# A change to a kernel

A Trainium2 kernel in raw Bass. Each change is traced through the code before it is run; then its result is given, and at the end why.

## The inputs

From the reference program:

~~~python
D_MODEL = 2048
BATCH = 1
SEQ = 256
DEPTH = 2
DEC_BATCH = 8
DEC_SEQ = 1
PAST_LEN = 2048
PAGE_SIZE = 128
RW_HD = 64
RW_W = D_MODEL // 4
RW_HEADS = RW_W // RW_HD
RW_LORA_W = 64
RW_LORA_A = 64
RW_LORA_V = 32
RW_LORA_G = 128
RW_P = 3 * RW_W + RW_LORA_W + RW_LORA_A + RW_LORA_G
RW_GN_EPS = 64e-5
RET_V = 128
RET_QK = 64
RET_W = 3 * D_MODEL // 8
RET_HEADS = RET_W // RET_V
RET_P = 2 * RET_HEADS * RET_QK + 2 * RET_W
ML_V = 128
ML_QK = 64
ML_W = D_MODEL - RW_W - RET_W
ML_HEADS = ML_W // ML_V
ML_P = 2 * ML_HEADS * ML_QK + 2 * ML_W + 2 * ML_HEADS
ML_GATE_CAP = 15.0
MIX_W = RW_W + RET_W + ML_W
P_TOTAL = RW_P + RET_P + ML_P
D_FF = ((8 * D_MODEL + 3 * 256 - 1) // (3 * 256)) * 256
CHUNK = 128
ROPE_BASE = 10000.0
LN_EPS = 1e-5
NORM_EPS = 1e-6
ALPHA = (2 * DEPTH) ** 0.25
BETA = (8 * DEPTH) ** -0.25
kernel_name = 'hymba_rwkv7_retnet_mlstm_step'
~~~

The reference program's inputs, by name, type and shape:

~~~text
x_prompt: float32 [1, 256, 2048]
x_sample: float32 [8, 1, 2048]
state_rw_shift: float32 [2, 8, 2048]
state_rw_wkv: float32 [2, 8, 8, 64, 64]
state_ret: float32 [2, 8, 6, 64, 128]
state_ml_c: float32 [2, 8, 6, 64, 128]
state_ml_n: float32 [2, 8, 6, 64]
state_ml_m: float32 [2, 8, 6]
ln0_g: float32 [2048]
ln0_b: float32 [2048]
w_in: float32 [2, 2048, 6412]
rw_mu: float32 [2, 1792]
rw_w0: float32 [2, 512]
rw_w2: float32 [2, 64, 512]
rw_a0: float32 [2, 512]
rw_a2: float32 [2, 64, 512]
rw_g2: float32 [2, 128, 512]
rw_kk: float32 [2, 512]
rw_ka: float32 [2, 512]
rw_rk: float32 [2, 512]
rw_lnx_g: float32 [2, 512]
rw_lnx_b: float32 [2, 512]
rw_v0: float32 [1, 512]
rw_v1: float32 [1, 2048, 32]
rw_vmu: float32 [1, 32]
rw_v2: float32 [1, 32, 512]
ml_ib: float32 [2, 6]
ml_fb: float32 [2, 6]
ml_norm: float32 [2, 768]
w_out: float32 [2, 2048, 2048]
ln1_g: float32 [2, 2048]
ln1_b: float32 [2, 2048]
w_gate: float32 [2, 2048, 5632]
w_up: float32 [2, 2048, 5632]
w_down: float32 [2, 5632, 2048]
ln2_g: float32 [2, 2048]
ln2_b: float32 [2, 2048]
~~~

## The kernel

This version passes the check below. Parts that the changes do not touch are left out, as marked.

~~~python
import numpy as np
import concourse.bass as bass
from concourse import mybir
F32 = mybir.dt.float32
F32R = mybir.dt.float32r
ALU = mybir.AluOpType
ACT = mybir.ActivationFunctionType
AX = mybir.AxisListType
D = 2048
SEQ, NS = 256, 8
T = SEQ + NS
TW = T + NS
TX = TW + 2
XW = -(-TX // 16) * 16
DEPTH = 2
KB = D // 128
# ... lines 17 to 31 left out
GC = 512
RING = 4
# ... lines 34 to 41 left out
TAIL = 12
# ... lines 43 to 51 left out
def constants():
    f = np.float32
    p, q = np.arange(128)[:, None], np.arange(128)[None, :]
    ident = (p == q)
# ... lines 56 to 63 left out
    masks = np.concatenate([strict, incl, neg] + [diagonal(m) for m in [first] + levels], 1).astype(f)
# ... lines 65 to 79 left out
    sel = np.zeros((32 + RW_HEADS, AH + 4, 128), f)
# ... lines 81 to 86 left out
    sums = np.concatenate([np.zeros((128, AH - 1)), np.ones((128, 1)), np.zeros((128, 127 + RW_HEADS - 2)),
                           head[:, None] == np.arange(2)[None], np.zeros((128, 126))], 1).astype(f)
    same = np.zeros((128, NS), f)
# ... lines 90 to 92 left out
    return {'c_mod8': mod8, 'c_base': base, 'c_ident2': ident2, 'c_masks': masks, 'c_rot': rot, 'c_ret': ret, 'c_gam': gam,
            'c_sel': sel.reshape(32 + RW_HEADS, -1), 'c_sums': sums}
def build(nc, a, o):
    mm, tr = nc.tensor.matmul, nc.tensor.transpose
    ds = bass.ds
    here = [-(-nc.sbuf_base // 32) * 32]
    def put(name, shape, dt=F32):
        n = int(np.prod(shape[1:])) * 4
        t = nc.alloc_sbuf_tensor_at(name, shape, dt, offset=here[0])
        here[0] += -(-n // 32) * 32
        return t
    x_at = here[0]
    xh = put("x_hi", [128, KB, XW], F32R)
    xl = put("x_lo", [128, KB, XW], F32R)
    raw = put("w_raw", [128, RING, 2, GC])
    wh = put("w_hi", [128, RING, 2, GC], F32R)
    wl = put("w_lo", [128, RING, 2, GC], F32R)
# ... lines 110 to 114 left out
    masks = put("masks", [128, 3 * 128 + 7 * 64])
    strict_incl, incl, neg = masks[:, 0:256], masks[:, 128:256], masks[:, 256:384]
    dmask = lambda i: masks[:, 384 + 64 * i:448 + 64 * i]
# ... lines 118 to 126 left out
    ident, halves, ones = (base[:, i, :] for i in range(3))
    arena = -(-here[0] // 64) * 64
    def at(name, off, shape, dt=F32):
        assert arena + off + int(np.prod(shape[1:])) * 4 <= nc.sbuf_usable_end, name
        return nc.alloc_sbuf_tensor_at(name, shape, dt, offset=arena + off)
    BLK, BLW = T * 4, TW * 4
# ... lines 133 to 154 left out
    F_R = 2 * FB * HW * 4
    F_SG = F_R + KB * BLK
    F_GU = F_SG + 4 * BLK
# ... lines 158 to 161 left out
    sg = at("sig_gate", F_SG, [128, 4, T])
# ... lines 163 to 171 left out
    P_LN = small[0]
    assert F_END + 1024 <= P_LN
    ln_s = little("ln_sum", [128, T])
    ln_m = little("ln_stat", [128, T])
    parts = at("row_parts", P_LN + T * 4, [128, T], F32R)
    prm_rows = [at("params_rows_first", F_SG, [PRM_ROWS, 128]), at("params_rows_next", F_R, [PRM_ROWS, 128])]
    prm0_tok = at("params0_rows", F_SG + 512, [32, 128])
# ... lines 179 to 211 left out
    shift_toks = [at("shift_rows_first", P_RET, [NS, D]), at("shift_rows_next", F_R + 512, [NS, D])]
    shift_out = at("shift_out", O_H + 2 * BLK, [1 + NS, D])
# ... lines 214 to 252 left out
    over_x = lambda name, off, shape: nc.alloc_sbuf_tensor_at(name, shape, F32, offset=x_at + off)
    X_L = KB * XW * 4
    gains = over_x("y_gains", 0, [128, 2, D])
    gains_s = at("y_gains_sample", F_END, [128, 2, 128])
    Y = over_x("y_tokens", X_L, [128, 2, D])
    ysm = over_x("y_sample_rows", X_L + 8 * D, [128, 128])
    ysq_s = over_x("y_sample_squares", X_L + 8 * D + 512, [128, 128])
    gcol = over_x("y_gain_columns", 8 * D, [128, 2, 128])
    mod8 = at("same_sample", P_LN, [128, 128])
    rsm = at("y_sample_columns", P_LN + 512, [128, 128])
    ycol = at("y_columns", P_LN + T * 4, [128, 46, 2])
# ... lines 264 to 272 stand in the diff
    xsq = at("x_sample_squares", 8 * D + 512, [128, 128])
    xcol = at("x_columns", 8 * D + 1024, [128, 64])
    st6 = xcol[:, 0:48].rearrange("p (t k) -> p t k", t=2)
    mv = xcol[:, 48:52].rearrange("p (t k) -> p t k", t=2)
    sd = xcol[:, 52:54]
    xm1, xnm, xm2, xsd = (xcol[:, 54 + i:55 + i] for i in range(4))
    sel_raw = at("selectors_loaded", P_RW, [128, AH + 4, 128])
    ps = nc.alloc_psum_tensor("psum", [128, 8, 512], F32)
# ... lines 281 to 286 left out
    S = Names()
# ... lines 288 to 316 left out
    def over(ap, n):
        return ap.unsqueeze(2).to_broadcast([ap.shape[0], ap.shape[1], n])
    def each(ap, m):
        return ap.unsqueeze(1).to_broadcast([ap.shape[0], m, ap.shape[1]])
# ... lines 321 to 326 left out
    def each2(ap, m):
        return ap.unsqueeze(1).unsqueeze(1).to_broadcast([ap.shape[0], m, 2, ap.shape[1]])
# ... lines 329 to 348 left out
        before = l * sum(width(p) - 1 for p in range(OPEN, IN_GROUPS + 4)) + sum(width(p) - 1 for p in range(OPEN, pos))
# ... lines 350 to 383 left out
    class Parts:
# ... lines 385 to 397 left out
        def to(self, name):
# ... lines 399 to 401 left out
            following = self.names.index(name) + 1
# ... lines 403 to 405 left out
    with block:
        @block.sync
        def _(sp):
# ... lines 409 to 412 left out
            def load(s, j, src, k0, c0):
                free(s)
                sp.dma_start(raw[:, j % RING, :, :], src[:, k0:k0 + 2, ds(c0, GC)]).then_inc(raw_loaded[j % RING], 16)
# ... lines 416 to 418 left out
            for l in range(DEPTH):
# ... lines 420 to 427 left out
                for i in range(8 * IN_GROUPS):
                    s, group, k = slab0(l, 'in') + i, IN_ORDER[i // 8], 2 * (i % 8)
                    if group == TAIL:
                        free(s)
                        rj, c0 = raw[:, s % RING], TAIL * GC
                        sp.dma_start(rj[:, :, 0:262], win[:, k:k + 2, c0:c0 + 262]).then_inc(raw_loaded[s % RING], 16)
                        sp.dma_start(rj[:, :, 288:294], win[:, k:k + 2, c0 + 262:c0 + 268]).then_inc(tail_loaded[s % RING], 16)
                        if l:
                            sp.dma_start(rj[:, :, 320:352], v1[:, k:k + 2, :]).then_inc(tail_loaded[s % RING], 16)
                    else:
                        load(s, s, win, k, GC * group)
# ... lines 439 to 482 left out
                for part in ((2, 3, 4, 0, 1), (5, 6, 7)):
                    for g in range(4):
                        for j in part:
                            load(s, s, wo, 2 * j, g * GC)
# ... lines 487 to 519 left out
                with sp.Fori(1, FF_GROUPS) as it:
                    for j in range(16):
                        load(it * 16 + (slab0(l, 'up') + j), j, wg if j < 8 else wu, 2 * (j % 8), it * GC)
                wd = a['w_down'][l].rearrange("(k p) n -> p k n", p=128)
                if l + 1 < DEPTH:
                    with sp.Fori(0, 2) as it:
                        for j in range(2 * DOWN_SLABS):
                            load(it * (2 * DOWN_SLABS) + (slab0(l, 'down') + j), j, wd, 2 * (j % DOWN_SLABS),
                                 it * (2 * GC) + GC * (j // DOWN_SLABS))
                else:
                    for j in range(4 * DOWN_SLABS):
                        load(slab0(l, 'down') + j, j, wd, 2 * (j % DOWN_SLABS), GC * (j // DOWN_SLABS))
                        if j == 28:
                            sp.wait_ge(S.x_taken, 3)
                            sp.dma_start(mod8[:, :], a['c_mod8']).then_inc(S.start_loaded, 16)
# ... lines 535 to 541 stand in the diff
                    sp.dma_start(o['y_sample'][:, 0, :].rearrange("s (b c) -> b s c", c=128), ysm[:, :]).then_inc(S.y_stored, 16)
                t, c = i // 4, GC * (i % 4)
                sp.wait_ge(S.ln_folded, 2 * DEPTH + i + (2 if i == 7 else 1))
                sp.dma_start(o['y_prompt'][0, 128 * t:128 * t + 128, c:c + GC], Y[:, t, c:c + GC]).then_inc(S.y_stored, 16)
            sp.wait_ge(S.y_stored, 16 * 9)
            sp.wait_ge(S.shift_stored, 32 * DEPTH)
            sp.wait_ge(S.rw_stored, 16 * 4 * DEPTH)
            sp.wait_ge(S.state_stored, 16 * 5 * DEPTH)
            sp.wait_ge(S.ml_stored, 16 * 10 * DEPTH)
        @block.tensor
        def _(pe):
# ... lines 553 to 634 left out
            def to_rows(src, n, w, bank0, sem):
                for b in range(n):
                    last = tr(ps[0:w, bank0 + b // 4, 128 * (b % 4):128 * (b % 4) + 128], src(b), ident)
                last.then_inc(sem, 1)
            def turn_layer(l, bank, c0):
                pe.wait_ge(S.prm_loaded, 16 * (13 * (l + 1) + l))
                pr = PRM_ROWS if l else PRM_ROWS - 4
                tr(ps[:, bank, c0:c0 + pr], prm_rows[l][0:pr, :], ident[0:pr, 0:pr])
                pe.wait_ge(S.shift_loaded, 16 * (l + 1))
                for b in range(KB):
                    last = tr(ps[:, bank + 1, c0 + 8 * b:c0 + 8 * b + 8], shift_toks[l][:, 128 * b:128 * b + 128],
                              ident[0:NS, 0:NS])
# ... lines 647 to 660 left out
            def turn_rows(blk, bank0, n):
                for b in range(n):
                    bank = ps[:, bank0 + b // 2, 256 * (b % 2):256 * (b % 2) + 256]
                    for t in range(2):
                        last = tr(bank[:, 128 * t:128 * t + 128], x_tok[:, t, 128 * (blk + b):128 * (blk + b) + 128], ident)
# ... lines 666 to 668 left out
            tr(ps[:, 0, 0:32], prm0_tok[:, :], ident[0:32, 0:32]).then_inc(S.prm0_turned, 1)
# ... lines 670 to 677 left out
            tr(ps[:, 1, 128:256], xs[:, :], ident).then_inc(S.x_turned, 1)
# ... lines 679 to 681 left out
            def attention(l, ml, n, bg):
# ... lines 683 to 686 left out
                for c in range(NCH):
# ... lines 688 to 692 left out
                    else:
                        pe.wait_ge(S.a_prepared, n + 1)
                        pe.wait_ge(S.bank_free, freed(l, IN_GROUPS - 1 if ml else IN_ORDER.index(6)))
                    for p in range(AP_):
                        tr(ps[:, 4, 128 * p:128 * p + 128], kw[:, p, CH * c:CH * c + CH], ident)
                    for h in range(AH):
                        last = tr(ps[:, 5 + h // 4, 128 * (h % 4):128 * (h % 4) + 128],
                                  vT(h)[:, CH * c:CH * c + CH], ident)
# ... lines 701 to 793 left out
            for l in range(DEPTH):
# ... lines 795 to 1001 left out
                for c in range(NCH):
                    tr(ps[:, 7, 8 * c:8 * c + AH], row(0)[:, CH * c:CH * c + CH], ident[0:AH, 0:AH])
# ... lines 1004 to 1017 left out
                tr(ps[0:AP_ * NS + AP_, 7, 0:128], mnf[:, :], ident).then_inc(S.state_turned, 1)
# ... lines 1019 to 1046 left out
            def turn(blk, bank0, n=4):
                for b in range(n):
                    for t in range(2):
                        last = tr(ps[:, bank0 + t, 128 * b:128 * b + 128], R[:, blk + b, 128 * t:128 * t + 128], ident)
                return last
            for j in range(YB):
# ... lines 1053 to 1055 left out
                if j in (30, 50, 74):
                    pe.wait_ge(S.evacuated, g0 + g)
                    last = turn(4 * (g - 1), 4 * ((g - 1) % 2))
                    if g == 3:
                        for i, name in enumerate(('ln2_g', 'ln2_b')):
                            last = tr(ps[:, 2, 128 * i:128 * i + 128], gcol[:, i, :], ident)
                    last.then_inc(S.y_turned, 1)
                if j in (2 * DOWN_SLABS, 3 * DOWN_SLABS):
                    pe.wait_ge(S.y_rows, g - 1)
                product(s + j, j, g0 + g, 2 * (j % DOWN_SLABS), FB - 1, hh, hl, T, setat=4 * (g % 2))
            pe.wait_ge(S.y_rows, 3)
            for n in range(4):
# ... lines 1068 to 1076 left out
                        mm(out, w0, hl[:, k, 0:T], start=False, stop=False)
                        last = mm(out, w0, hh[:, k, 0:T], start=False, stop=(k == FB - 1))
                last.then_inc(S.slab_used, 1)
                if n:
                    pe.wait_ge(S.ln_scaled, 10 * DEPTH + n)
                    if n == 3:
                        pe.wait_ge(S.y_rows, 4)
                    turn(11 + n, 2 * ((n - 1) % 2), 1).then_inc(S.y_turned, 1)
# ... lines 1085 to 1099 stand in the diff
            shifted(1)
            pe.wait_ge(S.ln_scaled, 10 * DEPTH + 5)
            tr(ps[:, 0, 128:256], rsm[:, :], ident).then_inc(S.y_turned, 1)
            shifted(2)
            shifted(3)
            for i, x in enumerate((sm1, sm2)):
                pe.wait_ge(S.ln_sum, 2 * DEPTH + 2 + i)
                mm(ps[:, 1, 128 + i:129 + i], mod8[:, :], x, start=True, stop=True).then_inc(S.ln_sum_all, 1)
# ... lines 1108 to 1110 left out
        def _(act):
            own = Own(act, S.act_steps)
            A = nc.scalar.activation
            def hi4(s0):
                for j in range(RING):
# ... lines 1116 to 1118 left out
                    A(wh[:, j, :, :], raw[:, j, :, :], ACT.Copy).then_inc(S.hi_ready, 1)
# ... lines 1120 to 1122 left out
            def hi1(s, turn=None):
# ... lines 1124 to 1127 left out
                A(wh[:, s % RING, :, :], raw[:, s % RING, :, :], ACT.Copy).then_inc(S.hi_ready, 1)
            def hi_in(l, i):
                turn = i // 4 - 2 * IN_ORDER.index(TAIL) if i < 8 * IN_GROUPS and IN_ORDER[i // 8] == TAIL else None
# ... lines 1131 to 1133 left out
            def behind(l, pos, plan_):
                def one(i):
                    at_, group = pos + i // 8, IN_ORDER[pos + i // 8]
                    for n in range(width(at_) if i % 8 == 7 else 0):
# ... lines 1138 to 1141 left out
                        if group < 3:
                            A(px[:, 4 * group + n, :], ps[:, n, 0:TW], ACT.Copy).then_inc(S.bank_free, 1)
                        elif group < 8:
                            A(pret[:, 4 * group - 14 + n, :], ps[:, n, 0:T], ACT.Copy).then_inc(S.bank_free, 1)
                        elif group == TAIL:
                            A(ptail[:, n, :], ps[:, n, 0:TW], ACT.Copy).then_inc(S.bank_free, 1)
                        else:
                            if group == 8 and n == 0:
                                act.wait_ge(S.a_done, 3 * l + 1)
                            A(pml[:, 4 * (group - 8) + n, :], ps[:, n, 0:T], ACT.Copy).then_inc(S.bank_free, 1)
# ... lines 1152 to 1154 left out
            act.dma_start(x_tok[:, 0:2, 0:D // 2], xp[:, :, 0:D // 2]).then_inc(S.x_loaded, 16)
            act.dma_start(x_tok[:, 0:2, D // 2:D], xp[:, :, D // 2:D]).then_inc(S.start_loaded, 16)
# ... lines 1157 to 1164 left out
            def early(n, s, gam_, bet_, ffn=None):
                def squares(q):
                    act.wait_ge(S.ln_centered, 4 * n + q + 1)
                    A(SQ[:, 4 * q:4 * q + 4, :], quarter(n, q), ACT.Square).then_inc(S.ln_squared, 1)
                def normal(i):
# ... lines 1170 to 1176 left out
                    A(xh[:, b0:b1, 0:T], Rp, ACT.Copy).then_inc(S.x_hi_ready, 1)
# ... lines 1178 to 1187 left out
                A(ln_m[:, :], ps[:, 5, 0:T], ACT.Sqrt, bias=eps[:, 0:1], scale=1.0 / D).then_inc(S.ln_std, 1)
# ... lines 1189 to 1207 left out
            def attention(l, ml, n, bg):
                for c in range(NCH):
                    bg.to(f'turn{c}')
                    act.wait_ge(S.a_turned, 2 * n + c + 1)
                    A(ktok[:, c, :], ps[:, 4, 0:384], ACT.Copy)
                    A(vtok[:, c, 0:512], ps[:, 5, :], ACT.Copy)
                    A(vtok[:, c, 512:768], ps[:, 6, 0:256], ACT.Copy).then_inc(S.a_tok, 1)
# ... lines 1215 to 1229 left out
                A(kst[:, :, :].rearrange("p a k -> p (a k)"), ps[:, 4, 0:128 * AP_], ACT.Copy).then_inc(S.a_kv_ready, 1)
# ... lines 1231 to 1258 left out
                if not ml:
                    act.wait_ge(S.bank_free, freed(l, IN_ORDER.index(7)))
                    A(rtmp[:, :, :], pret[:, 12:18, 0:T], ACT.Sigmoid).then_inc(S.a_gate, 1)
                if ml:
                    act.wait_ge(S.a_normed, n + 1)
                    A(oh[:, 10:14, :], ay[:, 0:4, :], ACT.Copy).then_inc(S.a_out_hi, 1)
                    bg.step()
                    act.wait_ge(S.a_out, n + 1)
                    A(oh[:, 14:16, :], ay[:, 4:6, :], ACT.Copy).then_inc(S.a_out_hi, 1)
                    bg.to('spread1')
                else:
# ... lines 1270 to 1272 left out
                    A(oh[:, 4:10, :], ay[:, :, :], ACT.Copy).then_inc(S.a_out_hi, 1)
# ... lines 1274 to 1279 left out
            act.dma_start(masks[:, :], a['c_masks']).then_inc(S.tables_loaded, 16)
# ... lines 1281 to 1284 left out
            def first_high(j):
                act.wait_ge(raw_loaded[j], 16)
                A(wh[:, j, :, :], raw[:, j, :, :], ACT.Copy).then_inc(S.hi_ready, 1)
# ... lines 1288 to 1294 left out
            def high_in(i):
                b0, b1 = PIECES[i]
                A(xh[:, b0:b1, 0:T], piece(0, i), ACT.Copy).then_inc(S.x_hi_ready, 1)
# ... lines 1298 to 1301 left out
            A(xsd, ps[:, 1, 1:2], ACT.Sqrt, bias=eps[:, 0:1], scale=1.0 / D).then_inc(S.ln_squared, 1)
            act.wait_ge(S.ln_centered, 1)
# ... lines 1304 to 1323 left out
            for l in range(DEPTH):
# ... lines 1325 to 1333 left out
                A(shift_out[:, :].rearrange("p (a b) -> p a b", a=4), ps[0:1 + NS, 4:8, :], ACT.Copy).then_inc(S.state_rows, 1)
# ... lines 1335 to 1349 left out
                A(gate[:, :, :], ps[:, 4:8, 0:T], ACT.Copy).then_inc(S.rw_g_taken, 1)
# ... lines 1351 to 1375 left out
                for c in range(NCH):
# ... lines 1377 to 1379 left out
                    A(tok[:, :, :], ps[:, 4:7, :], ACT.Copy).then_inc(S.rw_tok, 1)
                    for name in ('pairs', 'more', 'l'):
                        bg.to(f'{name}{c}')
                    if n == 0:
                        act.wait_ge(S.rw_v_mixed, 1)
                        A(vfirst[:, :, :], px[:, 8:12, 0:T], ACT.Copy).then_inc(S.rw_v_first, 1)
                    act.wait_ge(S.rw_l, n + 1)
                    for g, r in enumerate((upper, lower)):
                        last = A(pairs(lm[r, :, :]), halves_of(4, CH, RW_HEADS)[r, :, :, 64 * g:64 * g + 64], ACT.Copy)
                    last.then_inc(S.rw_l_kept, 1)
                    A(pairs(lmx[lower, :, :]), halves_of(4, CH, RW_HEADS)[lower, :, :, 0:64], ACT.Copy).then_inc(S.rw_l_kept, 1)
                    for lev in range(6):
                        bg.to(f'x{c}.{lev}')
                        for q in range(2):
# ... lines 1394 to 1397 left out
                            last = A(xm[r, hs, 0:w], ps[r, 4 + q, 0:4 * w].rearrange("p (h i) -> p h i", i=w), ACT.Copy)
                            if lev:
                                last = A(tm[r, hs, :], ps[r, 6 + q, 0:256].rearrange("p (h i) -> p h i", i=64), ACT.Copy)
# ... lines 1401 to 1404 left out
                    A(pairs(wsb[:, :].rearrange("p (h v) -> p h v", v=64)), halves_of(6, 64, RW_HEADS), ACT.Copy).then_inc(S.rw_w_kept, 1)
                    bg.to(f'u{c}')
                    act.wait_ge(S.rw_u, n + 1)
                    A(usb[:, :], ps[:, 4, :], ACT.Copy, scale=-1.0).then_inc(S.rw_u_kept, 1)
# ... lines 1409 to 1430 left out
                A(oh[:, 0:4, :], yt[:, :, :], ACT.Copy).then_inc(S.rw_out_hi, 1)
                def out_one(i):
                    q = i // 5
                    for n in range(4 if i % 5 == 4 else 0):
# ... lines 1435 to 1438 left out
                        A(R1[q][:, n, :], ps[:, n, 0:T], ACT.Copy).then_inc(S.bank_free, 1)
# ... lines 1440 to 1452 left out
                A(nrow[:, :], ps[0:AP_ * NS + AP_, 7, 0:128], ACT.Copy).then_inc(S.state_rows, 1)
# ... lines 1454 to 1474 left out
                else:
                    s = slab0(l, 'down')
                    for g, (j, m) in enumerate(((4, 28), (32, 20), (52, 24), (76, 12))):
# ... lines 1478 to 1482 left out
                        for t in range(2):
                            last = A(Y[:, t, GC * g:GC * g + GC], ps[:, 4 * (g % 2) + t, :], ACT.Copy)
                        if g == 2:
                            last = A(gains_s[:, :, :].rearrange("p a f -> p (a f)"), ps[:, 2, 0:256], ACT.Copy)
                        last.then_inc(S.y_rows, 1)
                    own(A(yroot, eps[:, 0:2], ACT.Sqrt))
            def last_rows(n):
                c = 3 * GC + 128 * n
                for t in range(2):
                    last = A(Y[:, t, c:c + 128], ps[:, 2 * (n % 2) + t, 0:128], ACT.Copy)
                last.then_inc(S.y_rows, 1)
            for n in range(3):
                act.wait_ge(S.y_turned, 4 + n)
                last_rows(n)
            act.wait_ge(S.ln_sum, 2 * DEPTH + 1)
# ... lines 1498 to 1504 stand in the diff
            own(A(nms, ps[:, 1, 128:129], ACT.Copy, scale=-1.0 / D))
            A(ysq_s[:, :], ysm[:, :], ACT.Square, bias=nms).then_inc(S.ln_squared, 1)
            act.wait_ge(S.ln_sum_all, 2 * DEPTH + 2)
            A(sds, ps[:, 1, 129:130], ACT.Sqrt, bias=eps[:, 0:1], scale=1.0 / D).then_inc(S.ln_std, 1)
        @block.vector
        def _(dve):
            v = nc.vector
            own = Own(dve, S.dve_steps)
            TT, TS, STT = v.tensor_tensor, v.tensor_scalar, v.scalar_tensor_tensor
# ... lines 1514 to 1520 left out
            def lo4(s0, slots=range(RING)):
                for j in slots:
                    dve.wait_ge(S.hi_ready, s0 + (j + 1))
                    TT(wl[:, j, :, :], raw[:, j, :, :], wh[:, j, :, :].bitcast(F32), ALU.subtract).then_inc(S.lo_ready, 1)
            def lo1(s):
                dve.wait_ge(S.hi_ready, s + 1)
                TT(wl[:, s % RING, :, :], raw[:, s % RING, :, :], wh[:, s % RING, :, :].bitcast(F32),
                   ALU.subtract).then_inc(S.lo_ready, 1)
            def out_part(l, i):
                s0, g0 = slab0(l, 'out'), group0(l, 'out')
                if i > 5 and i % 5 == 1 and i < OUT_A + 2:
                    q = (i - 6) // 5
                    dve.wait_ge(S.bank_free, freed(l, OUT_POS + q))
                    for x in (xh, xl):
                        own(STT(R1[q][:, :, :], x[:, 4 * q:4 * q + 4, 0:T].bitcast(F32), ALPHA, R1[q][:, :, :], ALU.mult, ALU.add))
# ... lines 1536 to 1548 left out
            def columns(src, at_):
                src = src.rearrange("p (c k) -> p k c", c=2)
                own(v.tensor_copy(xh[:, :, at_:at_ + 2], src))
                own(TT(xl[:, :, at_:at_ + 2], src, xh[:, :, at_:at_ + 2].bitcast(F32), ALU.subtract))
            def plain_low(n, q, gam_):
                dve.wait_ge(S.x_hi_ready, hi_ready0(n) + q + 1)
                for b in range(4):
                    last = STT(xl[:, 4 * q + b, 0:T], quarter(n, q)[:, b, :], gam_(4 * q + b), xh[:, 4 * q + b, 0:T].bitcast(F32),
                               ALU.mult, ALU.subtract)
                last.then_inc(S.x_ready, 1)
            def unmix(s, b0, g, z, more=None):
# ... lines 1560 to 1564 left out
                for b in range(4):
                    last = STT(z[:, b, :], ln_s[:, :], gwb[:, b, 0:1], ps[:, b0 + b, 0:T], ALU.mult, ALU.subtract)
                last.then_inc(S.evacuated, 1)
                dve.wait_ge(S.evacuated, g)
            def early(n, s, gam_, first, second, third):
# ... lines 1570 to 1573 left out
                own(TS(ln_s[:, :], ps[:, 4, 0:T], 1.0 / D, None, ALU.mult))
                for q in range(4):
                    Rq = quarter(n, q)
                    TT(Rq, Rq, each(ln_s[:, :], 4), ALU.subtract).then_inc(S.ln_centered, 1)
# ... lines 1578 to 1587 left out
                dve.wait_ge(S.ln_centered, 4 * n + 4)
# ... lines 1589 to 1591 left out
                def low(i):
                    b0, b1 = PIECES[i]
                    dve.wait_ge(S.x_hi_ready, hi_ready0(n) + 4 + i + 1)
                    TT(xl[:, b0:b1, 0:T], piece(n, i), xh[:, b0:b1, 0:T].bitcast(F32), ALU.subtract).then_inc(S.x_ready, 1)
# ... lines 1596 to 1619 left out
            def mix(l, b0, n, i):
                p, d = px[:, b0:b0 + n, :], diff[:, 0:n, :]
                if i == 0:
                    own(TT(d[:, :, 1:SEQ], p[:, :, 0:SEQ - 1], p[:, :, 1:SEQ], ALU.subtract))
                if i == 1:
                    own(TS(d[:, :, 0:1], p[:, :, 0:1], -1.0, None, ALU.mult))
                if i == 2:
                    own(TT(d[:, :, SEQ:T], p[:, :, T:TW], p[:, :, SEQ:T], ALU.subtract))
# ... lines 1628 to 1631 left out
            def behind_ret(l):
                r0 = 8 * IN_ORDER.index(0) - 8 * OPEN + 9
                def one(i):
# ... lines 1635 to 1638 left out
                    if i == r0:
                        dve.wait_ge(S.bank_free, freed(l, IN_ORDER.index(0)))
# ... lines 1641 to 1644 left out
            def residual_x(blk):
                Rb = R[:, blk:blk + 4, :]
                own(TS(Rb, xh[:, blk:blk + 4, 0:T].bitcast(F32), ALPHA, None, ALU.mult))
                own(STT(Rb, xl[:, blk:blk + 4, 0:T].bitcast(F32), ALPHA, Rb, ALU.mult, ALU.add))
# ... lines 1649 to 1654 left out
            def take_layer(l, bank, c0):
                dve.wait_ge(S.layer_turned, l + 1)
                npr = PRM_ROWS if l else PRM_ROWS - 4
                own(v.tensor_copy(prm2[:, l % 2, 0:npr], ps[:, bank, c0:c0 + npr]))
                sh = ps[:, bank + 1, c0:c0 + 128].rearrange("p (b s) -> p b s", s=NS)
                own(v.tensor_copy(xh[:, :, T:TW], sh))
                TT(xl[:, :, T:TW], sh, xh[:, :, T:TW].bitcast(F32), ALU.subtract).then_inc(S.layer_taken, 1)
# ... lines 1662 to 1668 left out
            def invert(n, sem):
# ... lines 1670 to 1672 left out
                TT(parts[32:32 + n, :], x, hi.bitcast(F32), ALU.subtract).then_inc(sem, 1)
            def attention(l, ml, n, bg):
# ... lines 1675 to 1692 left out
                of_head = pair(0, 2).unsqueeze(1).unsqueeze(3).to_broadcast([128, AP_, 2, NS])
                own(TT(ksp[:, :, :].rearrange("p a (e b) -> p a e b", b=NS), of_head,
                       k.unsqueeze(2).to_broadcast([128, AP_, 2, NS]), ALU.mult))
# ... lines 1696 to 1701 left out
                TT(vs[:, :, 2, :].rearrange("p a (e b) -> p a e b", b=NS), vsp,
                   vs[:, :, 0, :].bitcast(F32).rearrange("p a (e b) -> p a e b", b=NS), ALU.subtract).then_inc(S.a_kv_sample, 1)
# ... lines 1704 to 1731 left out
                for p in range(AP_):
# ... lines 1733 to 1738 left out
                    else:
                        STT(sam[:, p, :, :], sam[:, p, :, :], gam[:, p:p + 1], kv, ALU.mult, ALU.add).then_inc(S.a_pair_done, 1)
# ... lines 1741 to 1757 left out
                if ml:
# ... lines 1759 to 1768 left out
                    TS(mdn[:, :], mdn[:, :], 1e-36, None, ALU.max).then_inc(S.m_var, 1)
# ... lines 1770 to 1778 left out
                if ml:
                    TT(ay[:, 4:6, :], ay[:, 4:6, :], ps[:, 4:6, 0:T], ALU.mult).then_inc(S.a_out, 1)
                    bg.step()
                    for i, hs in enumerate((slice(0, 4), slice(4, 6))):
                        dve.wait_ge(S.a_out_hi, 3 * l + 2 + i)
                        TT(ol[:, 10 + hs.start:10 + hs.stop, :], ay[:, hs, :], oh[:, 10 + hs.start:10 + hs.stop, :].bitcast(F32),
                           ALU.subtract).then_inc(S.a_done, 1)
                    bg.to('spread1')
                else:
# ... lines 1788 to 1793 left out
                    TT(ol[:, 4:10, :], ay[:, :, :], oh[:, 4:10, :].bitcast(F32), ALU.subtract).then_inc(S.a_done, 1)
# ... lines 1795 to 1804 left out
            def low_in(i):
                b0, b1 = PIECES[i]
                dve.wait_ge(S.x_hi_ready, i + 1)
                TT(xl[:, b0:b1, 0:T], piece(0, i), xh[:, b0:b1, 0:T].bitcast(F32), ALU.subtract).then_inc(S.x_ready, 1)
# ... lines 1809 to 1820 left out
            last.then_inc(S.ln_centered, 1)
# ... lines 1822 to 1824 left out
            dve.sem_inc(S.ln_centered, 3)
# ... lines 1826 to 1829 left out
            TS(xs[:, :], xs[:, :], xnm, xsd, ALU.add, ALU.mult).then_inc(S.ln_scaled, 1)
# ... lines 1831 to 1850 left out
            for l in range(DEPTH):
# ... lines 1852 to 1909 left out
                dve.wait_ge(S.bank_free, freed(l, IN_ORDER.index(1)))
# ... lines 1911 to 1922 left out
                TS(namid[:, :, :], mid, DECAY, None, ALU.mult).then_inc(S.rw_cum, 1)
# ... lines 1924 to 1926 left out
                TS(ln_s[0:RW_HEADS, :], ps[0:RW_HEADS, 4, 0:T], 1e-24, None, ALU.max).then_inc(S.rw_kk_ss, 1)
# ... lines 1928 to 1938 left out
                if l:
                    dve.wait_ge(S.bank_free, freed(l, IN_ORDER.index(2)))
# ... lines 1941 to 1947 left out
                    dve.wait_ge(S.bank_free, freed(l, IN_ORDER.index(TAIL)))
# ... lines 1949 to 1951 left out
                    STT(ptail[r, 2, 0:T], diff[r, 0, :], vmu[r, :], ptail[r, 2, 0:T], ALU.mult, ALU.add).then_inc(S.rw_v_in, 1)
# ... lines 1953 to 1967 left out
                if l == 0:
                    dve.wait_ge(S.bank_free, freed(l, IN_ORDER.index(2)))
# ... lines 1970 to 1982 left out
                for c in range(NCH):
# ... lines 1984 to 2004 left out
                    STT(tm[:, :, :], tm[:, :, :], -1.0, each(ident2[:, :], RW_HEADS), ALU.mult, ALU.add).then_inc(S.rw_t_first, 1)
                    for lev in range(6):
# ... lines 2007 to 2017 left out
                        for q in range(2):
# ... lines 2019 to 2021 left out
                            if lev == 5:
                                yx = ps[upper, 6 + q, 0:256].rearrange("p (h i) -> p h i", i=64)
                                TS(ym[upper, hs, 64:128], yx, -1.0, None, ALU.mult).then_inc(S.rw_inverted, 1)
                            else:
                                yx = ps[:, 6 + q, 0:128].rearrange("p (h b i) -> p h b i", h=4, i=2 << lev)
                                y = ym[:, hs, 0:64].rearrange("p h (b t i) -> p h b t i", t=2, i=2 << lev)[:, :, :, 1, :]
                                TT(y, y, yx, ALU.subtract).then_inc(S.rw_masked, 1)
                    for name in ('w', 'u', 'out'):
# ... lines 2030 to 2033 left out
                        if c and name == 'w':
                            dve.wait_ge(S.bank_free, freed(l, IN_ORDER.index(TAIL)))
                            dve.wait_ge(S.mlb_loaded, 32 * (l + 1))
                            own(TS(mlb2[:, :], mlb[:, :], 1.0 / CAP, None, ALU.mult))
# ... lines 2038 to 2054 left out
                then(TT(srw[:, :, :, :], srw[:, :, :, :], wsam[:, :, :].unsqueeze(3).to_broadcast([128, 4, NS, 64]), ALU.mult))
# ... lines 2056 to 2060 left out
                own(TT(srw[:, :, :, :], srw[:, :, :, :], s1t[:, :, :, :], ALU.subtract))
# ... lines 2062 to 2072 left out
                STT(row(0), row(0), CAP, row(2), ALU.mult, ALU.subtract).then_inc(S.m_rows_c, 1)
# ... lines 2074 to 2085 left out
                for c in range(NCH):
                    cs = slice(CH * c, CH * c + CH)
                    then(v.tensor_tensor_scan(row(3)[:, cs], row(0)[:, cs], row(0)[:, cs], mcol[:, :] if c else 0.0, ALU.max, ALU.max))
                    if c + 1 < NCH:
                        then(TT(mcol[:, :], row(2)[:, CH * c + CH - 1:CH * c + CH], row(3)[:, CH * c + CH - 1:CH * c + CH], ALU.add))
                        then(v.tensor_copy(row(4)[:, CH * c + CH:CH * c + 2 * CH], mcol[:, :].to_broadcast([AH, CH])))
                TT(row(3)[:, SEQ:T], row(0)[:, SEQ:T], row(4)[:, SEQ:T], ALU.max).then_inc(S.m_rows_m, 1)
                own(TS(mparts[:, :, :], masks[:, 0:3 * T].rearrange("p (a t) -> p a t", t=T), 0.0, None, ALU.mult))
                bg.to('gn')
                dve.wait_ge(S.rw_gn_sum, 2 * l + 1)
                STT(yt[:, :, :], ps[:, 4:8, 0:T], -1.0 / RW_HD, yt[:, :, :], ALU.mult, ALU.add).then_inc(S.rw_gn_c, 1)
                dve.wait_ge(S.m_rows_m, l + 1)
                then(v.tensor_copy(mparts[0:AH, 0, :], row(3)))
                then(TT(mparts[32:32 + AH, 0, :], row(3), mparts[0:AH, 0, :].bitcast(F32), ALU.subtract))
# ... lines 2100 to 2102 left out
                for c in range(NCH):
                    cs = slice(CH * c, CH * c + CH)
                    then(TS(row(1)[:, cs], row(0)[:, cs], row(3)[:, CH * c + CH - 1:CH * c + CH], None, ALU.subtract))
                then(TT(row(1)[:, SEQ:T], row(0)[:, SEQ:T], row(3)[:, SEQ:T], ALU.subtract))
                TT(row(4), row(4), row(3), ALU.subtract).then_inc(S.m_rows_x, 1)
# ... lines 2108 to 2113 left out
                for b in range(4):
                    last = STT(yt[:, b, :], yt[:, b, :], col(l, 'rw_lnx_g', b), bonus[:, b, :], ALU.mult, ALU.add)
# ... lines 2116 to 2119 left out
                TT(ol[:, 0:4, :], yt[:, :, :], oh[:, 0:4, :].bitcast(F32), ALU.subtract).then_inc(S.rw_done, 1)
# ... lines 2121 to 2123 left out
                own(TS(pml[:, AP_:2 * AP_, 0:T], pml[:, AP_:2 * AP_, 0:T], 0.125, None, ALU.mult))
                dve.wait_ge(S.m_rows_e, l + 1)
                TT(mparts[32:32 + AH, 1, :], row(4), mparts[0:AH, 1, :].bitcast(F32), ALU.subtract)
                TT(mparts[32:32 + AH, 2, :], row(1), mparts[0:AH, 2, :].bitcast(F32), ALU.subtract).then_inc(S.m_rows_x, 1)
# ... lines 2128 to 2130 left out
                negm = neg.unsqueeze(1).unsqueeze(1).to_broadcast([128, AH, NCH, CH])
                TT(ssb[:, :, :, :].rearrange("p c h i -> p h c i"), negm,
                   ps[:, 4:7, :].rearrange("p a (e c i) -> p (a e) c i", c=NCH, i=CH), ALU.subtract).then_inc(S.m_exp_in, 1)
# ... lines 2134 to 2158 left out
                def gate_b():
                    dve.wait_ge(S.gate_sig, l * FF_GROUPS + 1)
                    for b in range(4):
                        last = STT(gu[:, b, :], gu[:, b, :], gwb[:, b, 1:2], sg[:, b, :], ALU.subtract, ALU.mult)
                    own(last)
                def up_a():
                    unmix(s1 + 16, 4, g1 + 2, sg)
                    own(TT(sg[:, :, :], sg[:, :, :], each(ln_m[:, :], 4), ALU.mult))
                    for b in range(4):
                        last = STT(gu[:, b, :], sg[:, b, :], gwb[:, b, 1:2], gu[:, b, :], ALU.subtract, ALU.mult)
# ... lines 2169 to 2172 left out
                    TT(hl[:, 0:4, 0:T], gu[:, :, :], hh[:, 0:4, 0:T].bitcast(F32), ALU.subtract).then_inc(S.hidden_ready, 1)
                early(2 * l + 1, s1, lambda b: col(l, 'ln1_g', b), gate_a, gate_b, up_a)
                dve.wait_ge(S.ml_stored, 160 * (l + 1))
                def hidden(it, turn=False):
# ... lines 2177 to 2192 left out
                    TT(hl[:, ds(it * 4, 4), 0:T], gu[:, :, :], hh[:, ds(it * 4, 4), 0:T].bitcast(F32), ALU.subtract).then_inc(S.hidden_ready, 1)
# ... lines 2194 to 2219 left out
                    columns(cols(l, 'ln2_g', 2 * KB), TW)
                    own(v.memset(gu[:, :, :], 0.0))
                    down(slab0(l, 'down'), 0, g, True)
                    down(slab0(l, 'down') + 2 * DOWN_SLABS, 8, g + 2, True)
            s, g0 = slab0(DEPTH - 1, 'down'), group0(DEPTH - 1, 'down')
            l = DEPTH - 1
            def gained(c0, c1):
# ... lines 2227 to 2233 stand in the diff
                    lo4(s + 44, range(3))
# ... lines 2235 to 2240 stand in the diff
                    own(last)
                if k in (20, 40, 64):
                    i = (20, 40, 64).index(k)
                    Rb = R[:, 4 * i:4 * i + 4, :]
# ... lines 2245 to 2254 stand in the diff
                    own(ins)
                    gained(GC * q, GC * q + GC)
            for n in range(4):
                dve.wait_ge(S.slab_used, s + YB + n + 1)
                Rb = R[:, 12 + n, :]
                TT(Rb, Rb, ps[:, 4 + n, 0:T], ALU.add).then_inc(S.ln_scaled, 1)
                if n == 2:
                    dve.wait_ge(S.y_rows, 5)
                    for t in range(2):
                        ins = v.bn_stats(yst[:, t, 18:24], Y[:, t, 3 * GC:3 * GC + 256])
                    own(ins)
                    gained(3 * GC, 3 * GC + 256)
            dve.wait_ge(S.y_rows, 6)
            for t in range(2):
                v.bn_stats(yst[:, t, 24:30], Y[:, t, 3 * GC + 256:3 * GC + 384])
            dve.wait_ge(S.y_turned, 7)
            for t in range(2):
                ins = v.bn_stats(yst[:, t, 30:36], ps[:, 2 + t, 0:128])
            own(ins)
            for t in range(2):
                last = v.bn_aggr(ymv[:, t, :], yst[:, t, :])
            last.then_inc(S.ln_sum, 1)
            dve.wait_ge(S.ln_scaled, 10 * DEPTH + 4)
# ... lines 2278 to 2284 stand in the diff
                t, c = i // 4, GC * (i % 4)
                dve.wait_ge(S.y_turned, (9, 10, 12, 13, 14, 15, 16, 17)[i])
                STT(Y[:, t, c:c + GC], Y[:, t, c:c + GC], ysd[:, t:t + 1], ps[:, 4 + i % 4, :], ALU.mult, ALU.add).then_inc(S.ln_folded, 1)
                if i == 1:
                    dve.wait_ge(S.y_rows, 9)
                    v.tensor_reduce(sm1, ysm[:, :], AX.X, ALU.add).then_inc(S.ln_sum, 1)
                if i == 3:
                    dve.wait_ge(S.ln_squared, 8 * DEPTH + 1)
                    v.tensor_reduce(sm2, ysq_s[:, :], AX.X, ALU.add).then_inc(S.ln_sum, 1)
                if i == 6:
                    dve.wait_ge(S.ln_std, 2 * DEPTH + 2)
                    own(v.reciprocal(sds, sds))
                    own(STT(ysm[:, :], ysm[:, :], nms, gains_s[:, 0, :], ALU.add, ALU.mult))
                    STT(ysm[:, :], ysm[:, :], sds, gains_s[:, 1, :], ALU.mult, ALU.add).then_inc(S.ln_folded, 1)
# ... lines 2299 to 2302 left out
_OUTS = [('y_prompt', (1, SEQ, D)), ('y_sample', (NS, 1, D)),
         ('p_shift', (DEPTH, 1, D)), ('p_wkv', (DEPTH, 1, RW_HEADS, RW_HD, RW_HD)), ('p_ret', (DEPTH, 1, AH, 64, AV)),
         ('p_mlc', (DEPTH, 1, AH, 64, AV)), ('p_mln', (DEPTH, 1, AH, 64)), ('p_mlm', (DEPTH, 1, AH)),
         ('s_shift', (DEPTH, NS, D)), ('s_wkv', (DEPTH, NS, RW_HEADS, RW_HD, RW_HD)), ('s_ret', (DEPTH, NS, AH, 64, AV)),
# ... lines 2307 to 2322 left out
~~~

## The check

Each version is built for the chip and then run in the instruction-level simulator with its race detector on. The run must end, and the outputs must be finite and agree with the reference within bounds. A version can fail by a data race, a semaphore race, a deadlock, NaN or inf, wrong values, a read of memory that it has not written, or a refusal by the build. The simulator fills memory that was never written with NaN and refuses most reads of bytes that still belong to an earlier tile. The race detector takes semaphore waits and drains, with what follows from them, as order. Queue order serves between TensorE's matmuls and transposes, except in the row-tile case below; on another engine it does not order a compute instruction's write after an earlier compute instruction's read, whatever the distance. It also counts as data races, when nothing orders them, two engines on one PSUM bank and 32-partition quadrant, reads included; two matmuls from different row tiles of one tiling mode into one bank and quadrant; and two Pool instructions in which different Q7 cores both read or both write the same 16 partitions, the cores being counted from each operand's start partition. A wait on an engine's compute instruction covers its earlier compute instructions. Most reads of SBUF or PSUM bytes last written under another tensor's name are refused, padding included.

## Change 1, to the kernel above

~~~diff
--- before.py
+++ after.py
@@ -264,9 +264,13 @@
     yst = ycol[:, 0:36, :].rearrange("p a b -> p (a b)").rearrange("p (t k) -> p t k", t=2)
     ymv, ysd, yroot = ycol[:, 36:38, :], ycol[:, 38, :], ycol[:, 39, :]
     sm1, nms, sm2, sds = (ycol[:, 40 + i, 0:1] for i in range(4))
-    ymr = ycol[:, 44:46, :]
-    yrow = over_x("y_mean_rows", 8 * D + 1024, [2, 256])
-    gain_rows = at("y_gain_rows", F_SG, [2, D])
+    nmr = ycol[:, 44, :]
+    ymr = at("y_mean_columns", P_LN + T * 4 + 384, [128, 2, 35], F32R)
+    nhi = at("y_mean_rounded", P_LN + T * 4 + 704, [128, 2], F32R)
+    yrow = nc.alloc_sbuf_tensor_at("y_mean_rows", [35, 256], F32R, offset=x_at + 8 * D + 1024)
+    gain_raw = at("y_gain_rows", F_SG, [35, D])
+    gain_rows = at("y_gain_parts", F_SG, [35, D], F32R)
+    gain_hi = nc.alloc_sbuf_tensor_at("y_gain_rounded", [35, GC], F32R, offset=x_at + X_L + 12 * GC)
     YB = 4 * DOWN_SLABS - 4
     x_tok = at("x_rows", 0, [128, 2, D])
     xs = at("x_sample_rows", 8 * D, [128, 128])
@@ -535,7 +539,8 @@
                             for i, name in enumerate(('ln2_g', 'ln2_b')):
                                 row_ = a[name][l].rearrange("(o d) -> o d", o=1).to_broadcast([128, D])
                                 sp.dma_start(gains[:, i, :], row_).then_inc(S.start_loaded, 16)
-                                sp.dma_start(gain_rows[i:i + 1, :], a[name][l].rearrange("(o d) -> o d", o=1)).then_inc(S.start_loaded, 16)
+                                for r in ((0, 2, 32, 34), (1, 33))[i]:
+                                    sp.dma_start(gain_raw[r:r + 1, :], a[name][l].rearrange("(o d) -> o d", o=1)).then_inc(S.start_loaded, 16)
             for i in range(8):
                 if i == 7:
                     sp.wait_ge(S.ln_folded, 2 * DEPTH + 8)
@@ -1085,15 +1090,15 @@
             pe.wait_ge(S.ln_scaled, 10 * DEPTH + 4)
             pe.wait_ge(S.y_rows, 5)
             turn(15, 2, 1).then_inc(S.y_turned, 1)
-            pe.wait_ge(S.start_loaded, 128)
+            pe.wait_ge(S.start_loaded, 192)
             def shifted(i):
                 if i >= 4:
                     pe.wait_ge(S.ln_folded, 2 * DEPTH + i - 3)
-                mm(ps[:, 4 + i % 4, :], yrow[0:2, 128 * (i // 4):128 * (i // 4) + 128], gain_rows[0:2, GC * (i % 4):GC * (i % 4) + GC],
+                mm(ps[:, 4 + i % 4, :], yrow[:, 128 * (i // 4):128 * (i // 4) + 128], gain_rows[:, GC * (i % 4):GC * (i % 4) + GC],
                    start=True, stop=True).then_inc(S.y_turned, 1)
             pe.wait_ge(S.ln_centered, 8 * DEPTH + 1)
             for t in range(2):
-                last = tr(ps[0:2, 1, 256 + 128 * t:384 + 128 * t], ymr[:, t, :], ident)
+                last = tr(ps[0:35, 1, 256 + 128 * t:384 + 128 * t], ymr[:, t, :].bitcast(F32), ident)
             last.then_inc(S.y_turned, 1)
             pe.wait_ge(S.y_rows, 8)
             shifted(0)
@@ -1498,7 +1503,7 @@
             A(ysd, ymv[:, :, 1], ACT.Sqrt, bias=eps[:, 0:1]).then_inc(S.ln_std, 1)
             last_rows(3)
             act.wait_ge(S.y_turned, 8)
-            A(yrow[0:2, :], ps[0:2, 1, 256:512], ACT.Copy).then_inc(S.y_rows, 1)
+            A(yrow[:, :], ps[0:35, 1, 256:512], ACT.Copy).then_inc(S.y_rows, 1)
             act.wait_ge(S.y_turned, 11)
             A(ysm[:, :], ps[:, 0, 128:256], ACT.Copy).then_inc(S.y_rows, 1)
             act.wait_ge(S.ln_sum_all, 2 * DEPTH + 1)
@@ -2227,7 +2232,14 @@
                 for t in range(2):
                     last = TT(Y[:, t, c0:c1], Y[:, t, c0:c1], gains[:, 0, c0:c1], ALU.mult)
                 own(last)
-            own(v.memset(ymr[:, :, 1], 1.0))
+            over2 = lambda x: x.unsqueeze(2).to_broadcast([128, 2, 2])
+            def gain_parts(c0):
+                own(v.tensor_copy(gain_hi[:, :], gain_raw[:, c0:c0 + GC]))
+                own(TT(gain_rows[32:35, c0:c0 + GC], gain_raw[32:35, c0:c0 + GC], gain_hi[32:35, :].bitcast(F32), ALU.subtract))
+                own(v.tensor_copy(gain_rows[0:3, c0:c0 + GC], gain_hi[0:3, :].bitcast(F32)))
+            zeros = masks[:, 0:70].rearrange("p (t k) -> p t k", t=2)
+            own(TS(ymr[:, :, :], zeros, 0.0, None, ALU.mult))
+            own(TS(ymr[:, :, 1:34:32], zeros[:, :, 0:2], 0.0, 1.0, ALU.mult, ALU.add))
             for k in range(4, 4 * DOWN_SLABS, 4):
                 lo4(s + k, (3,) if k == 44 else range(RING))
                 if k == 40:
@@ -2235,6 +2247,8 @@
                 if k <= 16:
                     residual_x(k - 4)
                 if k == 16:
+                    for c0 in range(0, D, GC):
+                        own(TS(gain_rows[:, c0:c0 + GC], masks[0:35, 0:GC], 0.0, None, ALU.mult))
                     dve.sem_inc(S.x_taken, 1)
                     for i, name in enumerate(('ln2_g', 'ln2_b')):
                         last = v.tensor_copy(gcol[:, i, :].rearrange("p (b s) -> p b s", s=NS), over(cols(l, name, KB), NS))
@@ -2245,10 +2259,12 @@
                     dve.wait_ge(S.slab_used, s + DOWN_SLABS * (i + 1))
                     TT(Rb, Rb, ps[:, 4 * (i % 2):4 * (i % 2) + 4, 0:T], ALU.add).then_inc(S.evacuated, 1)
                     dve.wait_ge(S.evacuated, g0 + i + 1)
+                if k in (52, 56, 60, 72):
+                    gain_parts(GC * (52, 56, 60, 72).index(k))
                 if k in (48, 68, 80):
                     q = (48, 68, 80).index(k)
                     if q == 0:
-                        dve.wait_ge(S.start_loaded, 128)
+                        dve.wait_ge(S.start_loaded, 192)
                     dve.wait_ge(S.y_rows, q + 1)
                     for t in range(2):
                         ins = v.bn_stats(yst[:, t, 6 * q:6 * q + 6], Y[:, t, GC * q:GC * q + GC])
@@ -2278,7 +2294,10 @@
             v.tensor_copy(rsm[:, :].rearrange("p (b s) -> p b s", s=NS), R[:, :, SEQ:T]).then_inc(S.ln_scaled, 1)
             dve.wait_ge(S.ln_std, 2 * DEPTH + 1)
             own(v.reciprocal(ysd, ysd))
-            STT(ymr[:, :, 0], ymv[:, :, 0], -1.0, ysd, ALU.mult, ALU.mult).then_inc(S.ln_centered, 1)
+            own(STT(nmr, ymv[:, :, 0], -1.0, ysd, ALU.mult, ALU.mult))
+            own(v.tensor_copy(nhi[:, :], nmr))
+            v.tensor_copy(ymr[:, :, 0:33:32], over2(nhi[:, :].bitcast(F32)))
+            TT(ymr[:, :, 2:35:32], over2(nmr), over2(nhi[:, :].bitcast(F32)), ALU.subtract).then_inc(S.ln_centered, 1)
             dve.wait_ge(S.y_rows, 7)
             gained(3 * GC + 256, 4 * GC)
             for i in range(8):
~~~

### Trace

1. The diff, hunk by hunk.
- Declarations: `nmr` takes `ycol[:, 44, :]`. `ymr` becomes an F32R tensor `y_mean_columns` [128, 2, 35]. `nhi` is new. `yrow` becomes F32R [35, 256]. `gain_raw` ("y_gain_rows", F32) and `gain_rows` ("y_gain_parts", F32R) both sit at `F_SG`. `gain_hi` is new over the x area.
- Sync: six row DMAs into `gain_raw` rows 0, 2, 32, 34 (gain) and 1, 33 (bias) replace two, all on `start_loaded`.
- TensorE: the wait goes from 128 to 192. `shifted` contracts over 35 partitions. The transpose writes `ps[0:35, 1, 256:512]`.
- ScalarE: `yrow` is copied with 35 partitions.
- VectorE: `gain_parts` is defined, and `ymr` is initialised from `masks`.
- VectorE, k == 16: `gain_rows` is zero-filled before `x_taken` is incremented.
- VectorE, k in (52, 56, 60, 72): `gain_parts` is called. The wait at k == 48 becomes 192.
- VectorE tail: the mean term is split into `nhi` and a remainder in `ymr`.

2. Semaphore count. The loop formerly issued two row DMAs; it now issues 4 + 2 = 6. Four more at 16 each give 128 + 64 = 192, which matches both changed waits. 192 is the full total, as 128 was, so the meaning of the wait is unchanged. Other waits on `start_loaded` in lines left out are not visible.

3. Space of the small tensors. `ycol` is [128, 46, 2], 368 bytes from P_LN + 1056. `ymr` starts at +384 and holds 70 × 4 = 280 bytes, ending at +664. `nhi` takes +704 to +712. All lie inside the 1056 bytes of `parts`, with no overlap among them. With TX = 274, XW = 288 and X_L = 16 × 288 × 4 = 18432. `yrow` covers 17408 to 18432, ending exactly at X_L. `Y` covers X_L to X_L + 16384. `gain_hi` starts at X_L + 12 × 512 = X_L + 6144 bytes and is 512 × 4 = 2048 bytes long, so it ends at X_L + 8192.

4. Does `gain_hi` overlap live data? `Y[:, 0, c]` sits at X_L + 4c. The range 6144 to 8192 is `Y[:, 0, 1536:2048]`, the fourth column group, `3 * GC` onward, on partitions 0 to 34. That group is first written by `last_rows(0)` after `act.wait_ge(S.y_turned, 4 + n)`. That turn waits on TensorE for `S.ln_scaled >= 10 * DEPTH + n`, which VectorE raises in the `for n in range(4)` loop after the k loop. The last `gain_parts` runs at k = 72, before that. A wait on an engine's compute instruction covers its earlier compute instructions, so the scratch use ends before `Y` claims the bytes. The earlier owner, `xl`, was last read by `residual_x` at k ≤ 16 on the same engine under `own`. This closes.

5. The zero fill against the DMAs. At k == 16 four `own(TS(gain_rows[...], masks[0:35, 0:GC], 0.0, ...))` write 35 × 2048 elements under "y_gain_parts", then `dve.sem_inc(S.x_taken, 1)`. Sync waits `S.x_taken >= 3` before the row DMAs. The order depends on `own` waiting for completion; the body of `Own` is left out. Columns 0:512 of `masks` include `neg`, 256:384. An infinite value there would give NaN when multiplied by 0.0. The existing `TS(mparts..., masks[:, 0:3 * T]..., 0.0, None, ALU.mult)` covers those columns, and the definition of `neg` is left out.

6. Who last wrote the bytes that `gain_parts` reads? The first line is `v.tensor_copy(gain_hi[:, :], gain_raw[:, c0:c0 + GC])`, with all 35 partitions read under "y_gain_rows". At k = 52, c0 = 0:
- Partitions 0, 1, 2, 32, 33, 34 were last written by the DMAs into `gain_raw[r:r + 1, :]`, under "y_gain_rows". The wait for 192 at k = 48 precedes the read.
- Partitions 3 to 31 were last written at k = 16 by the `TS` into `gain_rows`, under "y_gain_parts".
No printed line writes partitions 3 to 31 under "y_gain_rows". The check states that most reads of bytes last written under another tensor's name are refused, padding included. The two declarations are separate `at` calls with different names at the same offset. This read of 29 partitions × 2048 bytes is therefore refused at k = 52, on every schedule, by the printed lines alone.

7. The rest of `gain_parts`. The `TT` reads `gain_raw[32:35]` and `gain_hi[32:35]`. Both start at partition 32, so the two inputs share a quadrant, and it writes the same bytes elementwise under the other name. The last copy writes rows 0:3. Each c0 of 0, 512, 1024, 1536 is handled once, so no later call reads rows already rewritten. The matmul then reads `gain_rows` rows 0:3, 3:32 and 32:35, all last written under "y_gain_parts". The zero fill serves that read; it is the raw-name copy that it does not serve.

8. Arithmetic. Gain rows are 0: g_hi, 1: b_hi, 2: g_hi, 32: g_lo, 33: b_lo, 34: g_lo. In `ymr`, columns `0:33:32` (0, 32) receive nhi, columns `1:34:32` (1, 33) receive 1.0, and columns `2:35:32` (2, 34) receive nmr − nhi. The sum is nhi·g_hi + b_hi + nlo·g_hi + nhi·g_lo + b_lo + nlo·g_lo = nmr·g + b. Rows 3 to 31 are zero on both sides. The values are right.

9. Ordering of `ymr`. The two initial writes are under `own`. The unowned copy to columns 0 and 32 and the following `TT` to columns 2 and 34 touch disjoint elements. Both read `nhi` after its owned write, and the wait on `ln_centered` covers the earlier copy. The initial write to `ymr` lands on bytes of `parts`; its earlier readers are in lines left out.

10. PSUM and operands. The transpose now writes partitions 0 to 34 of bank 1, two quadrants. ScalarE reads them after `y_turned >= 8`. TensorE's later writes to bank 1 come after `pe.wait_ge(S.y_rows, 8)`, which is that copy's increment, so the two engines stay apart. `shifted` has lhsT and rhs both starting at partition 0, K = 35, 128 columns out and 512 wide, which is one bank. `yrow` and `gain_rows` are F32R and written by compute engines. Whether the build accepts an F32R tensor sharing its bytes with a DMA-written F32 tensor, the Trainium skill does not say.

11. Weighing. The counts, the arithmetic and the reuse of `Y` close. No printed line shows a refusal by the build. The read in step 6 is certain on every schedule and comes at k = 52 of the last layer's down loop, before any later effect. The forecast is a refused read of partitions 3 to 31 of `gain_raw`, whose bytes were last written as "y_gain_parts".

Verdict before the run: it reads memory that it has not written, or goes out of bounds (chance of passing: 14 in 100).

### Result

The version read memory that it had not written, or went out of bounds.

~~~text
RuntimeError: Attempt to read data for sbuf tensor y_gain_rows_176 (id: 133) accessed memory that's potentially conflicting with
  - y_gain_parts_177 (line 131, 
~~~

## Trying a fix

Step 6 of the trace found it. The message names a read of y_gain_rows_176 conflicting with y_gain_parts_177: the 35-partition copy in gain_parts meets partitions 3 to 31, last zero-filled under the other name. The message is cut after "line 131,". The copy must read only the loaded rows; the matmul still needs the zeros.

~~~diff
--- before.py
+++ after.py
@@ -2235,5 +2235,6 @@
             over2 = lambda x: x.unsqueeze(2).to_broadcast([128, 2, 2])
             def gain_parts(c0):
-                own(v.tensor_copy(gain_hi[:, :], gain_raw[:, c0:c0 + GC]))
+                for r in (slice(0, 3), slice(32, 35)):
+                    own(v.tensor_copy(gain_hi[r, :], gain_raw[r, c0:c0 + GC]))
                 own(TT(gain_rows[32:35, c0:c0 + GC], gain_raw[32:35, c0:c0 + GC], gain_hi[32:35, :].bitcast(F32), ALU.subtract))
                 own(v.tensor_copy(gain_rows[0:3, c0:c0 + GC], gain_hi[0:3, :].bitcast(F32)))
~~~

The two copies read rows 0 to 2 and 32 to 34, all written by the six DMAs, and the later lines read gain_hi in just those rows. Rows 3 to 31 keep their zeros under y_gain_parts for the matmul. Both copies start on a quadrant and are owned. The risks left are a second fault in the new overlays, such as a race with a left-out reader, and a conflict record coarser than a partition. Chance of passing: 82 in 100.

The patched version passed the check.

The run confirms that no refused read is left, and the outputs agree within the check's bounds; the patched version was not run on a chip. The patch removes the refused read for one more VectorE instruction per call, and gives up no part of the change. It changes no value that a later line uses, so by the code it only quiets the check. "The copy must read only the loaded rows" is too strong. The zero fill could go through `gain_raw`, with the last copy widened to rows 0:32. That was not run.

## Why change 1 failed

The deciding rule is the check's own: most reads of bytes last written under another tensor's name are refused. In the kernel before the change one [2, D] tensor held these rows and the DMAs wrote both, so the bytes that `shifted` read had one name.

By the code only the checker objects: the filler partitions hold zeros, and only `gain_hi[0:3]` and `gain_hi[32:35]` are used afterwards. No chip run was made.

The trace in hindsight. Step 6 decided it, and it holds.

The result bears on step 10's doubt: the build accepted the F32R tensor sharing bytes with the DMA-written F32 tensor. The patched version differs from the failing one only in `gain_parts`, so its pass settles, for the check, the doubts that rested on left-out lines: other waits on `start_loaded` (step 2), the body of `Own` and the values of `neg` (step 5), and the earlier readers of `parts` (step 9). The trace named no second fault, and the run showed none.

To carry over. When a change declares two tensors over some of the same bytes, list for each read of those bytes, partition by partition, the name under which those bytes were last written. A full-height copy through one name is refused where filler rows were zeroed through the other.
